# Two decoder layers with convolution, two attentions and grouped expert routing

A Trainium2 kernel in raw Bass, and a series of changes to it. Each change is traced through the code, then its result is given.

The kernel runs two layers over 256 tokens: a short convolution and two attention branches are gated and added to xs, then a mixture of 32 experts follows. The sync queue streams weights through a ring of five slots, each with its own landed semaphore. The tensor engine works through planned jobs on eight PSUM banks, counting each in pe_done, and begin waits until the bank's earlier job has been read, as counted by the scalar engine in act_freed and the vector engine in dve_freed. Within one engine, link or a direct wait orders an instruction behind the one before it. Experts run in pairs with 64 slots each, and flag_i makes four engines enter an extra loop when an expert has more tokens than slots.

## The inputs

The reference program's inputs, by name, type and shape:

~~~text
x: float32 [1, 256, 1024]
positions: int32 [1, 256]
attn_norm: float32 [2, 1024]
w_in: float32 [2, 1024, 6560]
b_gate: float32 [2, 3072]
conv_w: float32 [2, 3, 512]
w_out_conv: float32 [2, 512, 1024]
q_norm: float32 [2, 256]
kv_norm: float32 [2, 128]
w_uq: float32 [2, 256, 768]
w_ukv: float32 [2, 128, 1024]
w_out_mla: float32 [2, 512, 1024]
w_out_sb: float32 [2, 512, 1024]
w_o: float32 [2, 1024, 1024]
ffn_norm: float32 [2, 1024]
w_router_group: float32 [2, 1024, 4]
b_router_group: float32 [2, 4]
w_router_expert: float32 [2, 1024, 32]
b_router_expert: float32 [2, 32]
w_exp_gate: float32 [2, 32, 1024, 256]
w_exp_up: float32 [2, 32, 1024, 256]
w_exp_down: float32 [2, 32, 256, 1024]
final_norm: float32 [1024]
~~~

## The kernel

This version passes the check below. Parts that the changes do not touch are left out, as marked.

~~~python
from contextlib import ExitStack
import numpy as np
import concourse.bass as bass
from concourse import mybir
F32 = mybir.dt.float32
I32 = mybir.dt.int32
ALU = mybir.AluOpType
ACT = mybir.ActivationFunctionType
AX = mybir.AxisListType
P = 128
D = 1024
T = 256
TT = T // P
DC = D // P
DEPTH = 2
CW = 512
CB = CW // P
H = 8
NOPE, ROPE, VD = 64, 32, 64
QK = NOPE + ROPE
HALF = ROPE // 2
QR, KVR = 256, 128
SBD = 64
LAT = QR + KVR + ROPE
OFF_HC, OFF_BG, OFF_CG = 0, CW, 2 * CW
OFF_LAT = 3 * CW
OFF_SB = OFF_LAT + LAT
OFF_GATE = OFF_SB + 3 * CW
IN_COLS = OFF_GATE + 3 * D
NG, EPG = 4, 8
E = NG * EPG
FE = 256
FC = FE // P
SLOTS = 64
PAIRS = E // 2
OCTS = E // 8
EPS = 1e-6
NEG = -1e30
AREA = 21700
RING = 5
MAGIC = 1.5 * 2.0 ** 23
TWO_PI = 2.0 * np.pi
# ... lines 43 to 45 left out
PI_LOW = 3.1415925
INS = ["x", "positions", "attn_norm", "w_in", "b_gate", "conv_w", "w_out_conv", "q_norm", "kv_norm",
# ... lines 48 to 51 left out
    def __init__(self):
        self.jobs = {}
        self.n = 0
        self.freed = {"dve": 0, "act": 0}
        self.last = [None] * 8
        self.at = 0
    def add(self, key, by, banks=8):
        bank = self.at % banks
        self.at += 1
        self.place(key, by, bank)
    def place(self, key, by, bank, before=None):
        self.n += 1
        self.freed[by] += 1
        self.jobs[key] = (self.n, bank, by, self.freed[by], before if before else self.last[bank])
        self.last[bank] = key
def place_of(h):
    return (h % 2) * (H // 2) + h // 2
def head_at(place):
    return 2 * (place % (H // 2)) + place // (H // 2)
# ... lines 71 to 155 left out
def build(nc, A, freqs_d, out_d):
# ... lines 157 to 160 left out
    with ExitStack() as ctx:
        def sb(name, shape, dt=F32):
            return ctx.enter_context(nc.sbuf_tensor(name, shape, dt))
        def sem(name):
            return ctx.enter_context(nc.semaphore(name))
        bank = [ctx.enter_context(nc.psum_tensor(f"bank{i}", [P, 512], F32)) for i in range(8)]
# ... lines 167 to 238 left out
        PW = [cut(2, 8, SLOTS), cut(2, 8, SLOTS)]
# ... lines 240 to 251 left out
        rk = cut(2, E)
        over = cut(2, E)
        ocol = cut(2, 2)
        og = [xe[0].rearrange("p c n -> p (c n)"), xe[1].rearrange("p c n -> p (c n)")]
        o_gu = og[0].rearrange("p (g c n) -> p g c n", g=2, c=DC)
        o_dn = og[1][:, 0:FC * D].rearrange("p (c n) -> p c n", c=FC)
        o_e = gus
        o_a = yS[:, 0, 0:TT * FE].rearrange("p (t n) -> p t n", t=TT)
        o_aT = yS[:, 1, 0:FC * T].rearrange("p (c n) -> p c n", c=FC)
        flag_i = sb("flag_i", [P, DEPTH], I32)
        pe_done = sem("pe_done")
        dve_freed = sem("dve_freed")
        act_freed = sem("act_freed")
        dve_step = sem("dve_step")
        act_step = sem("act_step")
        freed = {"dve": dve_freed, "act": act_freed}
        landed = [sem(f"unit_landed{i}") for i in range(RING)]
        consts_made = sem("consts_made")
        iota_made = sem("iota_made")
# ... lines 271 to 311 left out
        def slot(name, l, i=0):
            return unit_of[(name, l, i)] % RING
        def cols_unit(name, l, i=0):
            w = LAT if name == "lat" else 512
            return ring[:, slot(name, l, i), 0:DC * w].rearrange("p (c n) -> p c n", c=DC)
        def rows_unit(name, l, i):
            return ring[:, slot(name, l, i), :].rearrange("p (c n) -> p c n", c=4)
        def gu_unit(l, e):
            return ring[:, slot("gu", l, e), :].rearrange("p (g c n) -> p g c n", g=2, c=DC)
        def dn_unit(l, pr):
            return ring[:, slot("dn", l, pr), :].rearrange("p (e c n) -> p e c n", e=2, c=FC)
        def wait_unit(eng, name, l, i=0):
            n = unit_of[(name, l, i)]
            eng.wait_ge(landed[n % RING], 32 * (n // RING + 1))
        def wait_pe(eng, *key):
            eng.wait_ge(pe_done, jobs[key][0])
        def wait_read(eng, *key):
            _, _, by, value, _ = jobs[key]
            eng.wait_ge(freed[by], value)
        def B(*key):
            return bank[jobs[key][1]]
        block = ctx.enter_context(nc.Block())
        @block.sync
        def _(sp):
            sp.dma_start(xs[:], A["x"].rearrange("b (t p) d -> p (b t) d", p=P)).then_inc(x_landed, 16)
            with nc.allow_non_contiguous_dma("small transposed vectors"):
                sp.dma_start(pos_i[:], A["positions"].rearrange("b (t p) -> p (b t)", p=P)).then_inc(once_landed, 16)
            sp.dma_start(frq[:], freqs_d.partition_broadcast(P)).then_inc(once_landed, 16)
            for n, (name, l, i) in enumerate(units):
                first_of_layer = name == "qs"
                if first_of_layer:
                    if l:
                        wait_pe(sp, "kv", l - 1, 3)
                        wait_pe(sp, "route", l - 1)
                        wait_read(sp, "route", l - 1)
                        wait_read(sp, "gate", l - 1, 1, 3)
                        wait_read(sp, "gather", l - 1, OCTS - 1, 6)
                        wait_read(sp, "gather", l - 1, OCTS - 1, 7)
                    s = small_landed[l]
                    with nc.allow_non_contiguous_dma("small transposed vectors"):
                        sp.dma_start(gains[:, 0, :], A["attn_norm"][l].rearrange("(p c) -> p c", c=DC)).then_inc(s, 16)
                        sp.dma_start(gains[:, 1, :], A["ffn_norm"][l].rearrange("(p c) -> p c", c=DC)).then_inc(s, 16)
                        sp.dma_start(lgain[:, 0:2], A["q_norm"][l].rearrange("(c p) -> p c", p=P)).then_inc(s, 16)
                        sp.dma_start(lgain[:, 2:3], A["kv_norm"][l].rearrange("(c p) -> p c", p=P)).then_inc(s, 16)
                        sp.dma_start(nbg[:], A["b_gate"][l].rearrange("(c p) -> p c", p=P)).then_inc(s, 16)
                        for k in range(3):
                            sp.dma_start(cw[:, k, :], A["conv_w"][l, k].rearrange("(c p) -> p c", p=P)).then_inc(s, 16)
                    sp.dma_start(rbias[:, 0:NG], A["b_router_group"][l].partition_broadcast(P)).then_inc(s, 16)
                    sp.dma_start(rbias[:, NG:], A["b_router_expert"][l].partition_broadcast(P)).then_inc(s, 16)
                    sp.dma_start(wr[:, :, 0:NG], A["w_router_group"][l].rearrange("(p c) n -> p c n", c=DC)).then_inc(s, 16)
                    sp.dma_start(wr[:, :, NG:], A["w_router_expert"][l].rearrange("(p c) n -> p c n", c=DC)).then_inc(s, 16)
                    sp.dma_start(wuq[:], A["w_uq"][l].rearrange("(c p) n -> p c n", p=P)).then_inc(s, 16)
                    sp.dma_start(wukv[:], A["w_ukv"][l]).then_inc(s, 16)
                if n >= RING:
                    wait_pe(sp, *unit_end(*units[n - RING]))
                s = landed[n % RING]
                if name in col0 or name == "gate":
                    c0 = OFF_GATE + 512 * i if name == "gate" else col0[name]
                    dst = cols_unit(name, l, i)
                    src = w_in[l].rearrange("(p c) n -> p c n", c=DC)[:, :, c0:c0 + dst.shape[2]]
                    for hh in range(2):
                        sp.dma_start(dst[:, 4 * hh:4 * hh + 4, :], src[:, 4 * hh:4 * hh + 4, :]).then_inc(s, 16)
                elif name in ("wy", "wo"):
                    src = w_o[l, CW * i:CW * (i + 1), :] if name == "wo" else w_y[i][l]
                    src = src.rearrange("(c p) n -> p c n", p=P)
                    dst = rows_unit(name, l, i)
                    for hh in range(2):
                        sp.dma_start(dst[:, 2 * hh:2 * hh + 2, :], src[:, 2 * hh:2 * hh + 2, :]).then_inc(s, 16)
                elif name == "gu":
                    dst = gu_unit(l, i)
                    for g, w in enumerate(("w_exp_gate", "w_exp_up")):
                        sp.dma_start(dst[:, g, :, :], A[w][l, i].rearrange("(p c) n -> p c n", c=DC)).then_inc(s, 16)
                else:
                    dst = dn_unit(l, i)
                    for j in range(2):
                        sp.dma_start(dst[:, j, :, :], A["w_exp_down"][l, 2 * i + j].rearrange("(p c) n -> p c n", c=FC)).then_inc(s, 16)
            wait_pe(sp, "gather", DEPTH - 1, OCTS - 1, DC - 1)
            sp.dma_start(fgain, A["final_norm"].partition_broadcast(P)).then_inc(final_landed, 16)
            sp.wait_ge(xn_ready, 2 * DEPTH * TT + 2)
            sp.dma_start(out_d.rearrange("b (t p) d -> p (b t) d", p=P), xs[:]).then_inc(out_stored, 16)
            sp.wait_ge(out_stored, 16)
        @block.gpsimd
        def _(pool):
            n = [0]
            def step(ins):
                n[0] += 1
                ins.then_inc(consts_made, 1)
                pool.wait_ge(consts_made, n[0])
            for t, v in ((ident, 0.0), (low, 1.0), (upx, 1.0), (ones, 1.0), (mneg, 0.0), (tneg, 0.0), (tkeep, -1.0)):
                step(nc.gpsimd.memset(t[:], v))
            def fill(t, op, mult, stepv, value):
                step(nc.gpsimd.affine_select(out=t[:], in_=t[:], compare_op=op, fill=value, base=0,
                                             pattern=[[stepv, P]], channel_multiplier=mult))
            fill(ident, ALU.not_equal, 1, -1, 1.0)
            fill(low, ALU.is_ge, 1, -1, 0.0)
            fill(upx, ALU.is_gt, -1, 1, 0.0)
            fill(mneg, ALU.is_ge, 1, -1, NEG)
            fill(tneg, ALU.is_gt, -1, 1, NEG)
            fill(tkeep, ALU.is_gt, -1, 1, 0.0)
            nc.gpsimd.iota(iot_i[:], [[1, SLOTS]], base=0, channel_multiplier=0).then_inc(iota_made, 1)
            CONSTS[0] = n[0]
            for l in range(DEPTH):
                pool.wait_ge(p_ready, 2 * l + 2)
                for o in range(OCTS):
                    if o >= 2:
                        wait_pe(pool, "sT", l, 4 * o - 5)
                    for t in range(TT):
                        nc.gpsimd.tensor_tensor(PW[o % 2][:, t, :, :], Ps[:, t, 8 * o:8 * o + 8, :],
                                                comb[:, t, 8 * o:8 * o + 8].unsqueeze(2).to_broadcast([P, 8, SLOTS]),
                                                ALU.mult).then_inc(pw_ready, 1)
                pool.wait_ge(flag_ready, l + 1)
                with pool.If(pool.value_load(flag_i[0:1, l:l + 1], min_val=0, max_val=1) != 0):
                    wait_pe(pool, "moe", l, 3)
                    with pool.Fori(0, E, 1) as e:
                        pool.wait_ge(o_used[l], e)
                        for g, w in enumerate(("w_exp_gate", "w_exp_up")):
                            pool.dma_start(o_gu[:, g, :, :], A[w][l, bass.ds(e, 1)].rearrange("e (p c) n -> p (e c) n", c=DC)).then_inc(o_landed[l], 16)
                        pool.dma_start(o_dn, A["w_exp_down"][l, bass.ds(e, 1)].rearrange("e (p c) n -> p (e c) n", c=FC)).then_inc(o_landed[l], 16)
        @block.tensor
        def _(pe):
            def begin(*key):
                before = jobs[key][4]
                if before:
                    wait_read(pe, *before)
                return B(*key)
            def blocks(name, l, unit, i, key, j):
                ps = begin(*key)
                w = cols_unit(unit, l, i)
                for b in range(2):
                    c0 = (2 * j + b) * P % 512
                    for c in range(DC):
                        mm = pe.matmul(ps[:, b * T:(b + 1) * T], w[:, c, c0:c0 + P], hT[:, c, :],
                                       start=c == 0, stop=c == DC - 1)
                mm.then_inc(pe_done, 1)
            def natural(name, l, t):
                ps = begin(name, l, t)
                w = cols_unit(name, l)
                for c in range(DC):
                    mm = pe.matmul(ps[:, 0:w.shape[2]], hT[:, c, t * P:(t + 1) * P], w[:, c, :],
                                   start=c == 0, stop=c == DC - 1)
                mm.then_inc(pe_done, 1)
            def turn_x(name, l, n):
                pe.wait_ge(xn_ready, TT * n + TT)
                for j in range(4):
                    ps = begin(name, l, j)
                    for cc in range(2):
                        for t in range(TT):
                            c = 2 * j + cc
                            mm = pe.transpose(ps[:, (2 * cc + t) * P:(2 * cc + t + 1) * P],
                                              xn[:, t, c * P:(c + 1) * P], ident[:])
                    mm.then_inc(pe_done, 1)
            def gate_and_y(l, b, src):
                for j in range(4):
# ... lines 465 to 471 left out
                    for bb in range(2):
                        m = 2 * j + bb
                        for c in range(CB):
                            mm = pe.matmul(ps[:, bb * T:(bb + 1) * T], w[:, c, m * P:(m + 1) * P], src[:, c, :],
                                           start=c == 0, stop=c == CB - 1)
                    mm.then_inc(pe_done, 1)
            pe.wait_ge(consts_made, CONSTS_N)
            for l in range(DEPTH):
# ... lines 480 to 564 left out
                for j in range(6):
# ... lines 566 to 569 left out
                    for i in range(per):
                        mm = pe.matmul(ps[:, i * nk:(i + 1) * nk], qT[0:QK, h0 + i, t * P:(t + 1) * P],
                                       kT[0:QK, h0 + i, 0:nk], start=True, stop=True)
                    mm.then_inc(pe_done, 1)
                wait_read(pe, "pvs", l, 1)
                gate_and_y(l, 2, osT)
                pe.wait_ge(pn_ready, l + 1)
                for j in range(6):
                    ps = begin("pT", l, j)
                    for i in range(4):
                        h = 4 * (j % 2) + i
                        src = (z1[:, h, :], z0[:, h, 0:P], z0[:, h, P:T])[j // 2]
                        mm = pe.transpose(ps[:, i * P:(i + 1) * P], src, ident[:])
                    mm.then_inc(pe_done, 1)
                wait_read(pe, "pT", l, 4)
                wait_read(pe, "pT", l, 5)
                for j in range(2):
                    ps = begin("pvm", l, j)
                    for i in range(4):
# ... lines 589 to 591 left out
                        mm = pe.matmul(o[:, P:T], vn[:, 1, h * VD:(h + 1) * VD], pt1[:, h, :], start=False, stop=True)
                    mm.then_inc(pe_done, 1)
                wait_read(pe, "pvm", l, 1)
                gate_and_y(l, 1, omT)
# ... lines 596 to 599 left out
                for j in range(4):
                    ps = begin("wo", l, j)
                    t, hh = j // 2, j % 2
                    for c in range(DC):
                        w = rows_unit("wo", l, c // 4)
                        mm = pe.matmul(ps[:, :], mT[:, c, t * P:(t + 1) * P], w[:, c % 4, hh * 512:(hh + 1) * 512],
                                       start=c == 0, stop=c == DC - 1)
                    mm.then_inc(pe_done, 1)
                turn_x("tr2", l, 2 * l + 1)
                wait_read(pe, "tr2", l, 2)
                wait_read(pe, "tr2", l, 3)
                ps = begin("route", l)
                for t in range(TT):
                    for c in range(DC):
                        mm = pe.matmul(ps[:, t * 64:t * 64 + NG + E], hT[:, c, t * P:(t + 1) * P], wr[:, c, :],
                                       start=c == 0, stop=c == DC - 1)
                mm.then_inc(pe_done, 1)
                pe.wait_ge(member_ready, l + 1)
                ps = begin("rank", l)
                pe.matmul(ps[:, 0:E], upx[:], member[:, 0, :], start=True, stop=True)
                pe.matmul(ps[:, E:2 * E], ones[:], member[:, 0, :], start=True, stop=False)
                pe.matmul(ps[:, E:2 * E], upx[:], member[:, 1, :], start=False, stop=True)
                pe.matmul(ps[:, 2 * E:3 * E], ones[:], member[:, 0, :], start=True, stop=False)
                pe.matmul(ps[:, 2 * E:3 * E], ones[:], member[:, 1, :], start=False, stop=True).then_inc(pe_done, 1)
                pe.wait_ge(p_ready, 2 * l + 2)
                def gather(o):
                    for c in range(DC):
                        ps = begin("gather", l, o, c)
                        for t in range(TT):
                            mm = pe.matmul(ps[:, :], xn[:, t, c * P:(c + 1) * P],
                                           Ps[:, t, 8 * o:8 * o + 8, :], start=t == 0, stop=t == TT - 1)
                        mm.then_inc(pe_done, 1)
                for o in range(OCTS):
                    gather(o)
                    wait_read(pe, "gather", l, o, DC - 2)
                    wait_read(pe, "gather", l, o, DC - 1)
                    for pr in range(4 * o, 4 * o + 4):
# ... lines 637 to 639 left out
                        for t in range(TT):
                            mm = pe.transpose(ps[:, t * P:(t + 1) * P], PW[o % 2][:, t, 2 * pr - 8 * o:2 * pr - 8 * o + 2, :], ident[:])
                        mm.then_inc(pe_done, 1)
                        wait_unit(pe, "gu", l, 2 * pr)
                        wait_unit(pe, "gu", l, 2 * pr + 1)
                        ps = begin("gu", l, pr)
                        for c in range(DC):
                            for g in range(2):
                                for e in range(2):
                                    s = (2 * pr + e) % 8 * SLOTS
                                    mm = pe.matmul(ps[e * SLOTS:(e + 1) * SLOTS, g * FE:(g + 1) * FE],
                                                   x_e[:, c, s:s + SLOTS], gu_unit(l, 2 * pr + e)[:, g, c, :],
                                                   start=c == 0 and g == 0, stop=c == DC - 1,
                                                   skip_group_check=True)
                        mm.then_inc(pe_done, 1)
                        wait_read(pe, "gu", l, pr)
                        ps = begin("guT", l, pr)
                        for g in range(2):
                            for c in range(FC):
                                mm = pe.transpose(ps[:, (FC * g + c) * P:(FC * g + c + 1) * P],
                                                  gus[:, pr % 2, g * FE + c:(g + 1) * FE:FC], ident[:])
                        mm.then_inc(pe_done, 1)
                        wait_read(pe, "guT", l, pr)
                        wait_unit(pe, "dn", l, pr)
                        for hh in range(2):
                            ps = begin("down", l, pr, hh)
                            for c in range(FC):
                                for e in range(2):
                                    mm = pe.matmul(ps[e * SLOTS:(e + 1) * SLOTS, :],
                                                   aT[:, pr % 2, c, 3, e * SLOTS:(e + 1) * SLOTS],
                                                   dn_unit(l, pr)[:, e, c, hh * 512:(hh + 1) * 512],
                                                   start=c == 0, stop=c == FC - 1, skip_group_check=True)
                            mm.then_inc(pe_done, 1)
                        wait_read(pe, "down", l, pr, 0)
                        wait_read(pe, "down", l, pr, 1)
                        wait_read(pe, "sT", l, pr)
                        for j in range(4):
                            if pr == 0:
                                begin("moe", l, j)
                            t, hh = j // 2, j % 2
                            mm = pe.matmul(B("moe", l, j)[:, :], sS[:, pr % 2, t * P:(t + 1) * P],
                                           yS[:, pr % 2, hh * 512:(hh + 1) * 512],
                                           start=pr == 0, stop=pr == PAIRS - 1, skip_group_check=True)
                            if pr == PAIRS - 1:
                                mm.then_inc(pe_done, 1)
                pe.wait_ge(flag_ready, l + 1)
                with pe.If(pe.value_load(flag_i[0:1, l:l + 1], min_val=0, max_val=1) != 0):
                    for key in (("moe", l, 3), ("down", l, PAIRS - 1, 0)):
                        wait_read(pe, *key)
                    with pe.Fori(0, E, 1) as e:
                        pe.wait_ge(o_landed[l], 48 * e + 48)
                        pe.wait_ge(o_used[l], e)
                        for t in range(TT):
                            for c in range(DC):
                                mm = pe.matmul(bank[t][:, :], hT[:, c, t * P:(t + 1) * P], o_gu[:, :, c, :],
                                               start=c == 0, stop=c == DC - 1)
                            mm.then_inc(o_gu_done[l], 1)
                        pe.wait_ge(o_act[l], 2 * e + 2)
                        for c in range(FC):
                            for t in range(TT):
                                mm = pe.transpose(bank[2][:, (TT * c + t) * P:(TT * c + t + 1) * P],
                                                  o_a[:, t, c:FE:FC], ident[:])
                        mm.then_inc(o_turned[l], 1)
                        pe.wait_ge(o_copied[l], e + 1)
                        for t in range(TT):
                            for hh in range(2):
                                for c in range(FC):
                                    mm = pe.matmul(bank[4 + 2 * t + hh][:, :], o_aT[:, c, t * P:(t + 1) * P],
                                                   o_dn[:, c, hh * 512:(hh + 1) * 512], start=c == 0, stop=c == FC - 1)
                        mm.then_inc(o_y[l], 1)
        @block.scalar
        def _(act):
            steps = [0]
            reads = [0]
            def link(ins):
                steps[0] += 1
                ins.then_inc(act_step, 1)
                act.wait_ge(act_step, steps[0])
            def done(ins, *key):
                reads[0] += 1
                assert jobs[key][2:4] == ("act", reads[0]), key
                ins.then_inc(act_freed, 1)
            def rms(n, parts, width, signal):
                for src, junk, k in parts:
                    last = act.activation(junk, src, ACT.Square, accum_out=nst[:, n, k:k + 1])
                link(last)
                for a, b, w in width:
                    last = act.activation(nst[:, n + 1, a:b], nst[:, n, a:b], ACT.Ln, scale=1.0 / w, bias=epst[:, 0:1])
                link(last)
                k = width[-1][1]
                act.activation(nst[:, n + 2, 0:k], nst[:, n + 1, 0:k], ACT.Exp, scale=-0.5).then_inc(signal, 1)
            def norm_x():
                rms(0, [(xs[:, t, :], xn[:, t, :], t) for t in range(TT)], [(0, TT, D)], ss_ready)
            def copy_pair(name, l, dst, scale=1.0):
                for j in range(2):
                    wait_pe(act, name, l, j)
                    done(act.activation(dst[:, 2 * j:2 * j + 2, :], B(name, l, j)[:, :], ACT.Copy, scale=scale), name, l, j)
            def turned(name, l, g):
                for j in (1, 3):
                    wait_pe(act, name, l, j)
                    for cc in range(2):
                        c = 2 * j + cc
                        ins = act.activation(hT[:, c, :], B(name, l, j)[:, cc * T:(cc + 1) * T], ACT.Copy,
                                             scale=gains[:, g, c:c + 1])
                    done(ins, name, l, j)
# ... lines 745 to 760 left out
            for l in range(DEPTH):
# ... lines 762 to 767 left out
                copy_pair("ks", l, ksT)
                for t in range(TT):
                    wait_pe(act, "lat", l, t)
                    done(act.activation(lat[:, t, :], B("lat", l, t)[:, 0:LAT], ACT.Copy), "lat", l, t)
                for j in range(6):
                    wait_pe(act, "z", l, j)
                    dst = z0[:, 2 * j:2 * j + 2, :] if j < 4 else z1[:, 4 * (j - 4):4 * (j - 3), :]
                    done(act.activation(dst, B("z", l, j)[:, :], ACT.Copy), "z", l, j)
                act.wait_ge(act_freed, jobs[("lat", l, 1)][3])
                rms(3, [(lat[:, t, c0:c1], latT.rearrange("p c n -> p (c n)")[:, TT * c0 + t * (c1 - c0):TT * c0 + (t + 1) * (c1 - c0)], 2 * i + t)
                        for i, (c0, c1) in enumerate(((0, QR), (QR, QR + KVR))) for t in range(TT)],
                    [(0, 2, QR), (2, 4, KVR)], lat_ss)
                act.wait_ge(z_abs, l + 1)
                act.activation(l0[:, :, :], l0[:, :, :], ACT.Exp)
                link(act.activation(l1[:, :, :], l1[:, :, :], ACT.Exp))
                act.activation(l0[:, :, :], l0[:, :, :], ACT.Ln, bias=1.0)
                act.activation(l1[:, :, :], l1[:, :, :], ACT.Ln, bias=1.0).then_inc(z_sp, 1)
                copy_pair("hc", l, hc)
                copy_pair("bg", l, bg)
                act.wait_ge(arg_ready, l + 1)
                act.activation(l0[:, :, :], z0[:, :, :], ACT.Exp).then_inc(a_ready, 1)
                act.activation(l1[:, :, :], z1[:, :, :], ACT.Exp).then_inc(a_ready, 1)
                for j in range(4):
                    t, hh = j // 2, j % 2
# ... lines 792 to 806 left out
                act.activation(z1[:, :, :], z1[:, :, :], ACT.Exp)
                act.activation(z0[:, :, :], z0[:, :, :], ACT.Exp).then_inc(exp_ready, 1)
                gates(l, 2)
                for j in (1, 3, 5):
# ... lines 811 to 817 left out
                act.activation(r4[:, 1, :, :], r4[:, 0, :, :], ACT.Exp)
                act.activation(r1[:, 4, :], r1[:, 3, :], ACT.Exp).then_inc(rt_b, 1)
                for o in range(OCTS):
                    for c in range(1, DC, 2):
# ... lines 822 to 824 left out
                    for pr in range(4 * o, 4 * o + 4):
                        wait_pe(act, "sT", l, pr)
                        done(act.activation(sS[:, pr % 2, :], B("sT", l, pr)[:, 0:T], ACT.Copy), "sT", l, pr)
                        wait_pe(act, "gu", l, pr)
                        done(act.activation(gus[:, pr % 2, :], B("gu", l, pr)[:, :], ACT.Copy), "gu", l, pr)
                        wait_pe(act, "guT", l, pr)
                        act.activation(aT[:, pr % 2, :, 0, :], B("guT", l, pr)[:, 0:FC * P], ACT.Exp,
                                       scale=-1.0).then_inc(eg_ready, 1)
                        wait_pe(act, "down", l, pr, 0)
                        done(act.activation(yS[:, pr % 2, 0:512], B("down", l, pr, 0)[:, :], ACT.Copy), "down", l, pr, 0)
                act.wait_ge(flag_ready, l + 1)
                with act.If(act.value_load(flag_i[0:1, l:l + 1], min_val=0, max_val=1) != 0):
                    with act.Fori(0, E, 1) as e:
                        for t in range(TT):
                            act.wait_ge(o_gu_done[l], 2 * e + t + 1)
                            act.activation(o_e[:, 0, t * FE:(t + 1) * FE], bank[t][:, 0:FE], ACT.Exp, scale=-1.0).then_inc(o_exp[l], 1)
                        act.wait_ge(o_turned[l], e + 1)
                        act.activation(o_aT[:, :, :], bank[2][:, :], ACT.Copy).then_inc(o_copied[l], 1)
            act.wait_ge(x_ready, 2 * DEPTH)
            rms(0, [(xs[:, t, :], hT[:, 4 * t:4 * t + 4, :], t) for t in range(TT)], [(0, TT, D)], ss_ready)
        @block.vector
        def _(dve):
            steps = [0]
            reads = [0]
            def link(ins):
                steps[0] += 1
                ins.then_inc(dve_step, 1)
                dve.wait_ge(dve_step, steps[0])
            def done(ins, *key):
                reads[0] += 1
                assert jobs[key][2:4] == ("dve", reads[0]), key
                ins.then_inc(dve_freed, 1)
            def newton(n, width):
                k = width[-1][1]
                for a, b, w in width:
                    last = dve.tensor_scalar(nst[:, n + 1, a:b], nst[:, n, a:b], 1.0 / w, EPS, ALU.mult, ALU.add)
                link(last)
                link(dve.tensor_tensor(nst[:, n + 1, 0:k], nst[:, n + 1, 0:k], nst[:, n + 2, 0:k], ALU.mult))
                link(dve.tensor_tensor(nst[:, n + 1, 0:k], nst[:, n + 1, 0:k], nst[:, n + 2, 0:k], ALU.mult))
                link(dve.tensor_scalar(nst[:, n + 1, 0:k], nst[:, n + 1, 0:k], -0.5, 1.5, ALU.mult, ALU.add))
                link(dve.tensor_tensor(nst[:, n + 2, 0:k], nst[:, n + 1, 0:k], nst[:, n + 2, 0:k], ALU.mult))
            def norm_x(n):
                dve.wait_ge(ss_ready, n + 1)
                newton(0, [(0, TT, D)])
                for t in range(TT):
                    dve.tensor_scalar(xn[:, t, :].rearrange("q (c p) -> q p c", c=DC), xs[:, t, :].rearrange("q (p c) -> q p c", c=DC),
                                      nst[:, 2, t:t + 1], None, ALU.mult).then_inc(xn_ready, 1)
            def turned(name, l, g):
                for j in (0, 2):
                    wait_pe(dve, name, l, j)
                    for cc in range(2):
                        c = 2 * j + cc
                        ins = dve.tensor_scalar(hT[:, c, :], B(name, l, j)[:, cc * T:(cc + 1) * T],
                                                gains[:, g, c:c + 1], None, ALU.mult)
                    done(ins, name, l, j)
# ... lines 880 to 926 left out
            for i, shift in ((1, 0.25), (0, 0.0)):
# ... lines 928 to 936 left out
                link(last)
            dve.tensor_copy(nst[:, 6, 0:1], nst[:, 6, 1:2]).then_inc(angles_ready, 1)
            dve.tensor_copy(nst[:, 6, 2:3], nst[:, 6, 3:4]).then_inc(const_ready, 1)
            dve.wait_ge(rope_ready, 1)
            dve.wait_ge(consts_made, CONSTS_N)
            for l in range(DEPTH):
# ... lines 943 to 950 left out
                dve.scalar_tensor_tensor(out=l0[:, :, :], in0=z0[:, :, :], scalar=-1.0, in1=z0[:, :, :], op0=ALU.mult, op1=ALU.min)
                dve.scalar_tensor_tensor(out=l1[:, :, :], in0=z1[:, :, :], scalar=-1.0, in1=z1[:, :, :], op0=ALU.mult, op1=ALU.min).then_inc(z_abs, 1)
                dve.wait_ge(lat_ss, l + 1)
                newton(3, [(0, 2, QR), (2, 4, KVR)])
# ... lines 955 to 966 left out
                dve.tensor_scalar(l0[:, :, P:T], l0[:, :, P:T], -1.0, None, ALU.mult)
                dve.tensor_tensor(l1[:, :, :], l1[:, :, :], keep, ALU.mult).then_inc(l_ready, 1)
                hide = tneg[:, :].unsqueeze(1).to_broadcast([P, H, P])
                dve.tensor_tensor(z0[:, :, 0:P], z0[:, :, 0:P], hide, ALU.add)
# ... lines 971 to 980 left out
                link(last)
                for k in (1, 0):
                    s = 2 - k
                    for c in range(CB):
                        last = dve.scalar_tensor_tensor(out=yc[:, c, s:T], in0=hc[:, c, 0:T - s], scalar=cw[:, k, c:c + 1],
                                                        in1=yc[:, c, s:T], op0=ALU.mult, op1=ALU.add)
                    link(last)
                wait_read(dve, "bg", l, 1)
                dve.tensor_tensor(yc[:, :, :], yc[:, :, :], bg[:, :, :], ALU.mult).then_inc(conv_ready, 1)
                dve.wait_ge(conv_ready, l + 1)
                for j in range(2):
                    wait_pe(dve, "latT", l, j)
                    for i, c in enumerate((0, 1) if j == 0 else (2,)):
                        ins = dve.tensor_scalar(latT[:, c, :], B("latT", l, j)[:, i * T:(i + 1) * T], lgain[:, c:c + 1], None, ALU.mult)
                    done(ins, "latT", l, j)
                for j in range(6):
                    wait_pe(dve, "cum", l, j)
                    m = z0[:, 2 * j:2 * j + 2, :] if j < 4 else z1[:, 4 * (j - 4):4 * (j - 3), :]
                    ins = dve.tensor_tensor(m, m, B("cum", l, j)[:, :].rearrange("p (a n) -> p a n", a=2 if j < 4 else 4), ALU.add)
                    done(ins, "cum", l, j)
                dve.wait_ge(dve_freed, reads[0])
                dve.tensor_copy(nst[:, 6, 0:1], nst[:, 6, 1:2]).then_inc(arg_ready, 1)
                wait_read(dve, "q", l, 3)
                for t in range(TT):
                    link(rotate(qn[:, t, :, NOPE:NOPE + HALF], qn[:, t, :, NOPE + HALF:QK], t, H))
                dve.tensor_copy(nst[:, 6, 0:1], nst[:, 6, 1:2]).then_inc(rope_q, 1)
                wait_read(dve, "kv", l, 3)
                for t in range(TT):
# ... lines 1009 to 1050 left out
                dve.wait_ge(dve_freed, reads[0])
                dve.tensor_copy(nst[:, 6, 0:1], nst[:, 6, 1:2]).then_inc(x_ready, 1)
                norm_x(2 * l + 1)
                turned("tr2", l, 1)
# ... lines 1055 to 1058 left out
                def bc(a, n):
                    return a.unsqueeze(2).to_broadcast([P, TT, n])
                def first_of(dst, at, top, n, tmp):
                    link(dve.tensor_tensor(tmp, at, bc(top, n), ALU.is_equal))
                    link(dve.tensor_tensor(tmp, tmp, countdown[n], ALU.mult))
                    link(dve.tensor_reduce(r1[:, 11, :], tmp, AX.X, ALU.max))
                    link(dve.tensor_tensor(dst, tmp, bc(r1[:, 11, :], n), ALU.is_equal))
# ... lines 1066 to 1092 left out
                link(dve.tensor_tensor(r8[:, 7, :, :], r8[:, 5, :, :], bc(r1[:, 4, :], EPG), ALU.mult))
                link(dve.tensor_tensor(r8[:, 7, :, :], r8[:, 7, :, :], r8[:, 2, :, :], ALU.add))
                link(dve.tensor_tensor(r8[:, 8, :, :], r8[:, 7, :, :], bc(r1[:, 8, :], EPG), ALU.mult))
                for g in range(NG):
                    last = dve.tensor_tensor(comb[:, :, EPG * g:EPG * (g + 1)], r8[:, 8, :, :], bc(r4[:, 2, :, g], EPG), ALU.mult)
                link(last)
                wait_pe(dve, "rank", l)
                link(dve.tensor_reduce(nst[:, 6, 4:5], B("rank", l)[:, TT * E:TT * E + E], AX.X, ALU.max))
                link(dve.tensor_scalar(nst[:, 6, 5:6], nst[:, 6, 4:5], float(SLOTS), None, ALU.is_gt))
                dve.tensor_copy(flag_i[:, l:l + 1], nst[:, 6, 5:6]).then_inc(flag_ready, 1)
                done(dve.scalar_tensor_tensor(out=rk[:, :, :], in0=B("rank", l)[:, 0:TT * E].rearrange("p (t n) -> p t n", t=TT),
                                              scalar=1.0, in1=member[:, :, :], op0=ALU.add, op1=ALU.mult), "rank", l)
                dve.wait_ge(dve_freed, reads[0])
                link(dve.tensor_scalar(rk[:, :, :], rk[:, :, :], -1.0, None, ALU.add))
                dve.scalar_tensor_tensor(out=over[:, :, :], in0=rk[:, :, :], scalar=float(SLOTS), in1=comb[:, :, :],
                                         op0=ALU.is_ge, op1=ALU.mult)
                for t in range(TT):
                    dve.tensor_tensor(Ps[:, t, :, :], iot[:, :].unsqueeze(1).to_broadcast([P, E, SLOTS]),
                                      rk[:, t, :].unsqueeze(2).to_broadcast([P, E, SLOTS]), ALU.is_equal).then_inc(p_ready, 1)
                for o in range(OCTS):
# ... lines 1113 to 1116 left out
                    for pr in range(4 * o, 4 * o + 4):
                        a = aT[:, pr % 2, :, :, :]
                        ps = B("guT", l, pr)[:, :].rearrange("p (g c s) -> p g c s", g=2, c=FC)
                        dve.wait_ge(eg_ready, PAIRS * l + pr + 1)
                        link(dve.tensor_scalar(a[:, :, 0, :], a[:, :, 0, :], 1.0, None, ALU.add))
                        link(dve.reciprocal(a[:, :, 1, :], a[:, :, 0, :]))
                        link(dve.tensor_tensor(a[:, :, 2, :], a[:, :, 1, :], ps[:, 0, :, :], ALU.mult))
                        done(dve.tensor_tensor(a[:, :, 3, :], a[:, :, 2, :], ps[:, 1, :, :], ALU.mult), "guT", l, pr)
                        wait_pe(dve, "down", l, pr, 1)
                        done(dve.tensor_copy(yS[:, pr % 2, 512:D], B("down", l, pr, 1)[:, :]), "down", l, pr, 1)
                for j in range(4):
                    t, hh = j // 2, j % 2
                    wait_pe(dve, "moe", l, j)
                    m = xs[:, t, hh * 512:(hh + 1) * 512]
                    done(dve.tensor_tensor(m, m, B("moe", l, j)[:, :], ALU.add), "moe", l, j)
                dve.wait_ge(dve_freed, reads[0])
                with dve.If(dve.value_load(flag_i[0:1, l:l + 1], min_val=0, max_val=1) != 0):
                    with dve.Fori(0, E, 1) as e:
                        for t in range(TT):
                            a = o_e[:, 0, t * FE:(t + 1) * FE]
                            b = o_e[:, 1, t * FE:(t + 1) * FE]
                            dve.wait_ge(o_exp[l], 2 * e + t + 1)
                            dve.tensor_scalar(a, a, 1.0, None, ALU.add).then_inc(o_step[l], 1)
                            dve.wait_ge(o_step[l], 7 * e + 3 * t + 1)
                            dve.reciprocal(b, a).then_inc(o_step[l], 1)
                            dve.wait_ge(o_step[l], 7 * e + 3 * t + 2)
                            dve.tensor_tensor(a, b, bank[t][:, 0:FE], ALU.mult).then_inc(o_step[l], 1)
                            dve.wait_ge(o_step[l], 7 * e + 3 * t + 3)
                            dve.tensor_tensor(o_a[:, t, :], a, bank[t][:, FE:2 * FE], ALU.mult).then_inc(o_act[l], 1)
                        dve.tensor_copy(ocol[:, 0, :], over[:, :, bass.ds(e, 1)].rearrange("p t e -> p (t e)")).then_inc(o_step[l], 1)
                        dve.wait_ge(o_step[l], 7 * e + 7)
                        dve.wait_ge(o_y[l], e + 1)
                        for t in range(TT):
                            for hh in range(2):
                                m = xs[:, t, hh * 512:(hh + 1) * 512]
                                ins = dve.scalar_tensor_tensor(out=m, in0=bank[4 + 2 * t + hh][:, :], scalar=ocol[:, 0, t:t + 1],
                                                               in1=m, op0=ALU.mult, op1=ALU.add)
                        ins.then_inc(o_used[l], 1)
                    dve.wait_ge(o_used[l], E)
                dve.tensor_copy(nst[:, 6, 0:1], nst[:, 6, 1:2]).then_inc(x_ready, 1)
            dve.wait_ge(ss_ready, 2 * DEPTH + 1)
            newton(0, [(0, TT, D)])
            dve.wait_ge(final_landed, 16)
# ... lines 1160 to 1162 left out
SMALL = 14
CONSTS_N = 13
CONSTS = [0]
def turned_probs(eng, l, j, done, wait_pe, B, pt0, pt1, by):
    wait_pe(eng, "pT", l, j)
    h0 = 4 * (j % 2)
    dst = (pt0[:, h0:h0 + 4, 0:P], pt0[:, h0:h0 + 4, P:T], pt1[:, h0:h0 + 4, :])[j // 2]
    src = B("pT", l, j)[:, :].rearrange("p (h q) -> p h q", h=4)
    if by == "act":
        done(eng.activation(dst, src, ACT.Copy), "pT", l, j)
    else:
        done(eng.tensor_copy(dst, src), "pT", l, j)
def kernel(**inputs):
# ... lines 1176 to 1179 left out
    for name in INS:
        a = np.ascontiguousarray(inputs[name])
        arrays[f"in_{name}"] = a
        aps[name] = nc.dram_tensor(f"in_{name}", a.shape, mybir.dt.from_np(a.dtype), kind="ExternalInput").ap()
    freqs = (np.float32(10000.0) ** (-np.arange(HALF, dtype=np.float32) / np.float32(HALF))).astype(np.float32)
    arrays["in_freqs"] = freqs
    freqs_d = nc.dram_tensor("in_freqs", freqs.shape, F32, kind="ExternalInput").ap()
    out_d = nc.dram_tensor("out_x", (1, T, D), F32, kind="ExternalOutput").ap()
# ... lines 1188 to 1191 left out
~~~

## The check

Each version is built for the chip and then run in the instruction-level simulator with its race detector on. The run must end, and the outputs must be finite and agree with the reference within bounds. A version can fail by a data race (a PSUM bank conflict among them), a semaphore race, a deadlock, NaN or inf, wrong values, a read of memory that it has not written, or a refusal by the build. The simulator fills memory that was never written with NaN and refuses most reads of bytes that still belong to an earlier tile.

## Change 1, to the kernel above

~~~diff
--- before.py
+++ after.py
@@ -258,7 +258,7 @@
         o_e = gus
         o_a = yS[:, 0, 0:TT * FE].rearrange("p (t n) -> p t n", t=TT)
         o_aT = yS[:, 1, 0:FC * T].rearrange("p (c n) -> p c n", c=FC)
-        flag_i = sb("flag_i", [P, DEPTH], I32)
+        flag_i = sb("flag_i", [P, 1], I32)
         pe_done = sem("pe_done")
         dve_freed = sem("dve_freed")
         act_freed = sem("act_freed")
@@ -420,7 +420,7 @@
                                                 comb[:, t, 8 * o:8 * o + 8].unsqueeze(2).to_broadcast([P, 8, SLOTS]),
                                                 ALU.mult).then_inc(pw_ready, 1)
                 pool.wait_ge(flag_ready, l + 1)
-                with pool.If(pool.value_load(flag_i[0:1, l:l + 1], min_val=0, max_val=1) != 0):
+                with pool.If(pool.value_load(flag_i[0:1, 0:1], min_val=0, max_val=1) != 0):
                     wait_pe(pool, "moe", l, 3)
                     with pool.Fori(0, E, 1) as e:
                         pool.wait_ge(o_used[l], e)
@@ -683,7 +683,7 @@
                             if pr == PAIRS - 1:
                                 mm.then_inc(pe_done, 1)
                 pe.wait_ge(flag_ready, l + 1)
-                with pe.If(pe.value_load(flag_i[0:1, l:l + 1], min_val=0, max_val=1) != 0):
+                with pe.If(pe.value_load(flag_i[0:1, 0:1], min_val=0, max_val=1) != 0):
                     for key in (("moe", l, 3), ("down", l, PAIRS - 1, 0)):
                         wait_read(pe, *key)
                     with pe.Fori(0, E, 1) as e:
@@ -833,7 +833,7 @@
                         wait_pe(act, "down", l, pr, 0)
                         done(act.activation(yS[:, pr % 2, 0:512], B("down", l, pr, 0)[:, :], ACT.Copy), "down", l, pr, 0)
                 act.wait_ge(flag_ready, l + 1)
-                with act.If(act.value_load(flag_i[0:1, l:l + 1], min_val=0, max_val=1) != 0):
+                with act.If(act.value_load(flag_i[0:1, 0:1], min_val=0, max_val=1) != 0):
                     with act.Fori(0, E, 1) as e:
                         for t in range(TT):
                             act.wait_ge(o_gu_done[l], 2 * e + t + 1)
@@ -1099,7 +1099,7 @@
                 wait_pe(dve, "rank", l)
                 link(dve.tensor_reduce(nst[:, 6, 4:5], B("rank", l)[:, TT * E:TT * E + E], AX.X, ALU.max))
                 link(dve.tensor_scalar(nst[:, 6, 5:6], nst[:, 6, 4:5], float(SLOTS), None, ALU.is_gt))
-                dve.tensor_copy(flag_i[:, l:l + 1], nst[:, 6, 5:6]).then_inc(flag_ready, 1)
+                dve.tensor_copy(flag_i[:], nst[:, 6, 5:6]).then_inc(flag_ready, 1)
                 done(dve.scalar_tensor_tensor(out=rk[:, :, :], in0=B("rank", l)[:, 0:TT * E].rearrange("p (t n) -> p t n", t=TT),
                                               scalar=1.0, in1=member[:, :, :], op0=ALU.add, op1=ALU.mult), "rank", l)
                 dve.wait_ge(dve_freed, reads[0])
@@ -1130,7 +1130,7 @@
                     m = xs[:, t, hh * 512:(hh + 1) * 512]
                     done(dve.tensor_tensor(m, m, B("moe", l, j)[:, :], ALU.add), "moe", l, j)
                 dve.wait_ge(dve_freed, reads[0])
-                with dve.If(dve.value_load(flag_i[0:1, l:l + 1], min_val=0, max_val=1) != 0):
+                with dve.If(dve.value_load(flag_i[0:1, 0:1], min_val=0, max_val=1) != 0):
                     with dve.Fori(0, E, 1) as e:
                         for t in range(TT):
                             a = o_e[:, 0, t * FE:(t + 1) * FE]
~~~

The change shrinks flag_i from one column per layer to one column that both layers write and load. Two things are to be checked: whether the second layer's tensor_copy into flag_i is ordered after the first layer's value_load on every engine, the pool engine included, and whether each engine's value_load after flag_ready reaches l + 1 returns layer l's flag.

`dve.tensor_copy(flag_i[:], nst[:, 6, 5:6])` runs once per layer, so layer 1 writes the very bytes that layer 0 loaded. The tensor engine's layer 0 load precedes its layer 1 "rank" job, which `wait_pe(dve, "rank", l)` awaits before the copy. The scalar engine's load precedes its second increment of `lat_ss`, which `dve.wait_ge(lat_ss, l + 1)` awaits. The vector engine's own load feeds a branch that it must pass first. These three are ordered.

The pool engine makes 4 * 2 = 8 increments of `pw_ready` in layer 0, all before its load. A clear flag skips the body and its `o_landed` increments. Next comes `pool.wait_ge(p_ready, 2 * l + 2)`, a wait for 4, and the vector engine makes increments 3 and 4 only after its layer 1 copy. No pool signal follows the load and precedes that copy, so the write to flag_i races with the pool engine's read.

At the second place, three engines get their own layer's flag. The pool engine, released by flag_ready at 1, has nothing that keeps layer 1's value out of its layer 0 load.

Verdict: it fails with a data race.

Result: the version failed with a data race.

~~~text
RaceCondition: Single-core race (core 0)
WRITE(flag_i) without proper synchronization with prior op READ(flag_i) which is Pool_sequencer instruction #39, but this WRITE is only synchronized with Pool_sequencer instructions through #38.
Prior Instruction I-533 :  PL TensorLoad wait:S[flag_ready]>=1 out=[R[Pool_tmp_load_flag_i_532]] in=[dt.int32@flag_i_set:[[1, 1], [1, 1]]] 
Current Instruction I-6616 : DVE TensorCopy wait:S[dve_step]>=261 out=[dt.int32@flag_i_set:[[1, 128], [1, 1]]] in=[dt.float32@nst_set+53:[[64, 128], [1, 1]]]  update:S[flag_ready]++1
~~~

## Change 2, to the kernel above

~~~diff
--- before.py
+++ after.py
@@ -774,12 +774,12 @@
                     dst = z0[:, 2 * j:2 * j + 2, :] if j < 4 else z1[:, 4 * (j - 4):4 * (j - 3), :]
                     done(act.activation(dst, B("z", l, j)[:, :], ACT.Copy), "z", l, j)
                 act.wait_ge(act_freed, jobs[("lat", l, 1)][3])
-                rms(3, [(lat[:, t, c0:c1], latT.rearrange("p c n -> p (c n)")[:, TT * c0 + t * (c1 - c0):TT * c0 + (t + 1) * (c1 - c0)], 2 * i + t)
+                rms(3, [(lat[:, t, c0:c1], latT[:, 0, 0:c1 - c0], 2 * i + t)
                         for i, (c0, c1) in enumerate(((0, QR), (QR, QR + KVR))) for t in range(TT)],
                     [(0, 2, QR), (2, 4, KVR)], lat_ss)
                 act.wait_ge(z_abs, l + 1)
-                act.activation(l0[:, :, :], l0[:, :, :], ACT.Exp)
-                link(act.activation(l1[:, :, :], l1[:, :, :], ACT.Exp))
+                act.activation(l0[:, :, :], l0[:, :, :], ACT.Exp, scale=-1.0)
+                link(act.activation(l1[:, :, :], l1[:, :, :], ACT.Exp, scale=-1.0))
                 act.activation(l0[:, :, :], l0[:, :, :], ACT.Ln, bias=1.0)
                 act.activation(l1[:, :, :], l1[:, :, :], ACT.Ln, bias=1.0).then_inc(z_sp, 1)
                 copy_pair("hc", l, hc)
~~~

The change sends all four Square outputs of the latent rms to the start of latT[:, 0, :] and adds scale=-1.0 to the Exp over l0 and l1. Two things are to be checked: whether the Exp yields the term that Ln with bias=1.0 needs, given the sign z_abs leaves in l0 and l1, and whether the overlapping latT writes are ordered or harmless.

The vector engine forms l0 and l1 with `scalar=-1.0`, `op0=ALU.mult` and `op1=ALU.min`, which is min(-z, z) = -|z|. A plain Exp gives e^-|z|, at most 1. With `scale=-1.0` it gives e^|z|: for z = 3, Ln with bias 1.0 yields 3.05 where 0.049 was formed before. The term is off by |z|, a fault of values.

In rms the loop issues four Squares, and `link(last)` stands only after the loop. Their outputs are now latT[:, 0, 0:256] twice, then latT[:, 0, 0:128] twice; the old offsets 0, 256, 512 and 640 were disjoint. Issue order alone does not finish the first Square: the Trainium skill's page "VectorE: DVE Perf Modes" tells of a ScalarE accumulator output read stale by the next instruction without a semaphore.

The second Square therefore writes 256 columns that the first is not known to have finished, a write-write race. It is met first, because the Squares precede `act.wait_ge(z_abs, l + 1)` in the scalar stream. rms does not read latT back, so this overlap by itself breaks the check's rule without changing a sum in nst.

Verdict: it fails with a data race.

Result: the version failed with a data race.

~~~text
RaceCondition: Single-core race (core 0)
WRITE(area) without proper synchronization with prior op WRITE(area) which is Activation instruction #23, but this WRITE is only synchronized with Activation instructions through #16.
Prior Instruction I-4752 : ACT Activation wait:S[act_freed]>=8 out=[dt.float32@area_set+19264:[[21700, 128], [1, 256]], dt.float32@nst_set+24:[[64, 128], [1, 1]]] in=[dt.float32@area_set+9216:[[21700, 128], [1, 256]], 0, 1, 0] func=ActivationFunctionType.Square 
Current Instruction I-4753 : ACT Activation out=[dt.float32@area_set+19264:[[21700, 128], [1, 256]], dt.float32@nst_set+25:[[64, 128], [1, 1]]] in=[dt.float32@area_set+9632:[[21700, 128], [1, 256]], 0, 1, 0] func=ActivationFunctionType.Square 
~~~

## Change 3, to the kernel above

~~~diff
--- before.py
+++ after.py
@@ -832,16 +832,8 @@
                                        scale=-1.0).then_inc(eg_ready, 1)
                         wait_pe(act, "down", l, pr, 0)
                         done(act.activation(yS[:, pr % 2, 0:512], B("down", l, pr, 0)[:, :], ACT.Copy), "down", l, pr, 0)
-                act.wait_ge(flag_ready, l + 1)
-                with act.If(act.value_load(flag_i[0:1, l:l + 1], min_val=0, max_val=1) != 0):
-                    with act.Fori(0, E, 1) as e:
-                        for t in range(TT):
-                            act.wait_ge(o_gu_done[l], 2 * e + t + 1)
-                            act.activation(o_e[:, 0, t * FE:(t + 1) * FE], bank[t][:, 0:FE], ACT.Exp, scale=-1.0).then_inc(o_exp[l], 1)
-                        act.wait_ge(o_turned[l], e + 1)
-                        act.activation(o_aT[:, :, :], bank[2][:, :], ACT.Copy).then_inc(o_copied[l], 1)
             act.wait_ge(x_ready, 2 * DEPTH)
-            rms(0, [(xs[:, t, :], hT[:, 4 * t:4 * t + 4, :], t) for t in range(TT)], [(0, TT, D)], ss_ready)
+            rms(0, [(xs[:, t, :], xn[:, 0, :], t) for t in range(TT)], [(0, TT, D)], ss_ready)
         @block.vector
         def _(dve):
             steps = [0]
~~~

The change removes the scalar engine's branch on flag_i and moves the final rms scratch output from hT to xn[:, 0, :]. Two things are to be checked: whether every wait on o_exp and o_copied in the other engines' branches can still be met, and whether xn[:, 0, :] can take both Square outputs without conflicting with each other or with the fgain load.

The vector branch opens with `dve.wait_ge(o_exp[l], 2 * e + t + 1)`, a wait for 1, and the tensor branch holds `pe.wait_ge(o_copied[l], e + 1)`. The only increments of both semaphores stood in the removed block. With flag_i set, the vector engine would stop there, the tensor engine would stop at `pe.wait_ge(o_act[l], 2 * e + 2)`, and the run would deadlock. With flag_i clear, both bodies are skipped and the run goes on to the final rms.

There `act.wait_ge(x_ready, 2 * DEPTH)` precedes two Squares, for t = 0 and t = 1. Both write all 1024 columns of xn[:, 0, :], where hT[:, 4 * t:4 * t + 4, :] gave each its own half. rms calls link only after its loop, so the first Square carries no increment and the second no wait.

The second write to xn is unordered against the first, which is a data race whatever bytes fgain takes. The sums go to separate nst columns and rms reads no scratch, so between these two writes only the check's rule is broken.

Verdict: it fails with a data race.

Result: the version failed with a data race.

~~~text
RaceCondition: Single-core race (core 0)
WRITE(xn) without proper synchronization with prior op WRITE(xn) which is Activation instruction #355, but this WRITE is only synchronized with Activation instructions through #354.
Prior Instruction I-5380 : ACT Activation wait:S[x_ready]>=4 out=[dt.float32@xn_set:[[2048, 128], [1, 1024]], dt.float32@nst_set:[[64, 128], [1, 1]]] in=[dt.float32@xs_set:[[2048, 128], [1, 1024]], 0, 1, 0] func=ActivationFunctionType.Square 
Current Instruction I-5381 : ACT Activation out=[dt.float32@xn_set:[[2048, 128], [1, 1024]], dt.float32@nst_set+1:[[64, 128], [1, 1]]] in=[dt.float32@xs_set+1024:[[2048, 128], [1, 1024]], 0, 1, 0] func=ActivationFunctionType.Square  update:S[act_step]++1
~~~
